# A change to a kernel

A Trainium2 kernel in raw Bass. Each change is traced through the code before it is run; then its result is given, and at the end why.

## The inputs

From the reference program:

~~~python
D_MODEL = 1024
BATCH = 1
SEQ = 512
DEPTH = 1
CTX_LEN = 256
GRID_W = 64
GLA_HEADS = 4
GLA_DK = 128
GLA_DV = 256
GLA_RANK = 16
GLA_TAU = 16.0
GLA_CHUNK = 64
GLA_QK = GLA_HEADS * GLA_DK
GLA_V = GLA_HEADS * GLA_DV
RET_HEADS = 4
RET_DK = 128
RET_DV = 256
RET_CHUNK = 128
RET_QK = RET_HEADS * RET_DK
RET_V = RET_HEADS * RET_DV
ROPE_BASE = 10000.0
N_GROUPS = 4
EXPERTS_PER_GROUP = 8
N_EXPERTS = N_GROUPS * EXPERTS_PER_GROUP
TOP_K = 2
EXPERT_FF = 256
MOE_BLOCK = 128
NORM_EPS = 1e-6
IN_SPLITS = (GLA_QK, GLA_QK, GLA_V, GLA_V, GLA_RANK, GLA_RANK,
             RET_QK, RET_QK, RET_V, RET_V, D_MODEL, D_MODEL)
IN_WIDTH = sum(IN_SPLITS)
PLE_DIM = 256
ROPE_THETA = 500000.0
EPS = 1e-6
NEG_INF = -1e30
MIX_WIDTH = D_MODEL
MLA_V_DIM = 64
MLA_NOPE_DIM = 64
MLA_ROPE_DIM = 32
MLA_QK_DIM = MLA_NOPE_DIM + MLA_ROPE_DIM
MLA_WIDTH = MIX_WIDTH // 2
MLA_HEADS = MLA_WIDTH // MLA_V_DIM
MLA_Q_RANK = 3 * D_MODEL // 8
MLA_KV_RANK = 4 * MLA_V_DIM
Q_BLOCK = 128
def setup_inputs(seed=0):
    out = dict(first_inputs(seed))
    for name, value in second_inputs(seed + 1).items():
        if name != "x":
            out[name + "_2"] = value
    return out
def setup_inputs(seed=0):
    import zlib
    import numpy as np
    out = dict(_drawn_inputs(seed))
    spreads = {}
    factors = {}
    for name, (base, spread) in spreads.items():
        noise = np.random.default_rng([zlib.crc32(name.encode()), seed]).standard_normal(out[name].shape)
        drawn = base * np.exp(spread * noise) if base else spread * noise
        out[name] = __import__('jax').numpy.asarray(drawn.astype(out[name].dtype))
    for name, factor in factors.items():
        out[name] = (out[name] * factor).astype(out[name].dtype)
    return out
~~~

## The kernel

This version passes the check below. Parts that the changes do not touch are left out, as marked.

~~~python
# ... lines 1 to 4 stand in the diff
F32 = mybir.dt.float32
U32 = mybir.dt.uint32
I32 = mybir.dt.int32
ALU = mybir.AluOpType
ACT = mybir.ActivationFunctionType
AX = mybir.AxisListType
P = 128
D = 1024
KD = D // P
S = 512
NT = S // P
CT = 256
NCT = CT // P
TOK = S + CT
NCH = TOK // P
WBLK = 512
# ... lines 21 to 33 left out
class Env:
    def __init__(self, nc, ctx, dram):
        self.nc, self.ctx, self.dram = nc, ctx, dram
        self.turns = [0] * 8
        self.tile_no = 0
        self.blocks = []
        self.block_tile = {}
        self.issued = 0
        self.used = 0
        self.shared = {}
        self.chained = 0
    def sb(self, name, shape, dt=F32):
        return self.ctx.enter_context(self.nc.sbuf_tensor(name, shape, dt))
    def sem(self, name):
        return self.ctx.enter_context(self.nc.semaphore(name))
    def again(self, name, n):
        if name not in self.shared:
            self.shared[name] = [self.sem(name), 0]
        sem, base = self.shared[name]
        self.shared[name][1] += n
        return sem, base
# ... lines 55 to 60 left out
    def tiles(self, n):
        return [self.tile() for _ in range(n)]
# ... lines 63 to 74 left out
def load_blocks(env, sp, ahead=2):
# ... lines 76 to 80 left out
        env.issued = b + 1
# ... lines 82 to 84 left out
class Chain:
    def __init__(self, env):
        self.env, self.sem = env, env.again("dve_chain", 0)[0]
    def __call__(self, eng, ins):
        ins.then_inc(self.sem, 1)
        self.env.chained += 1
        eng.wait_ge(self.sem, self.env.chained)
# ... lines 92 to 101 stand in the diff
def stage_modulation(env, rows):
    nc, dram = env.nc, env.dram
    tiles = env.tiles(12)
# ... lines 105 to 107 left out
    with ExitStack() as st:
        row = st.enter_context(nc.sbuf_tensor("ada_row", [2, 6 * D], F32))
# ... lines 110 to 113 left out
        with nc.Block() as block:
# ... lines 115 to 156 left out
            def _(pe):
# ... lines 158 to 174 left out
                for i, t in enumerate(t_bc):
                    bank_ready(env, pe, t)
                    at = (2 if i < 2 else 5) * D + (i % 2) * WBLK
# ... lines 178 to 183 left out
        self.env, self.src, self.nt, self.xn = env, src, nt, xn
# ... lines 185 to 188 left out
        self.inv_done, _ = env.again("norm_inv", 1)
# ... lines 190 to 208 left out
def stage_norm(env, name, src, parts, dst, store=None, made=None):
# ... lines 210 to 213 left out
        rows = made or NormRows(env, st, name, src, nt, st.enter_context(nc.sbuf_tensor(name + "_xn", [P, nt, D], F32)))
# ... lines 215 to 267 left out
    nc, dram = env.nc, env.dram
    hT = env.hT
# ... lines 270 to 276 left out
    for half in range(2):
        v_t.append([(t, env.tile()) for t in range(NCH)])
        b_v.append(env.take_block(v_t[half][-1][1]))
    lr_in, keep_set, e_done, ln_done, g_done, c_done = (
        env.sem(n) for n in ("lr_in", "keep_set", "gate_exp", "gate_ln", "gate_log", "gate_sum"))
# ... lines 282 to 285 left out
        gate = st.enter_context(nc.sbuf_tensor("gate_log", [P, 2 * H1, TOK], F32))
        ea = B.sum
        keep = st.enter_context(nc.sbuf_tensor("keep", [P, TOK], F32))
# ... lines 289 to 376 left out
    G = 1.0 / 16.0
# ... lines 378 to 390 left out
    arg_s, exp_s, mul_s, dec_s, zero_s, sq_s, rms_s, inv_s, nrm_s = (env.sem(n) for n in names)
    with ExitStack() as stk:
        T = lambda n, s: stk.enter_context(nc.sbuf_tensor("g_" + n, s, F32))
# ... lines 394 to 579 left out
    nc, hT = env.nc, env.hT
# ... lines 581 to 586 left out
    (mul_s, mul0), (y_s, _) = env.again("br_gated", KD), env.again("br_merged", 0 if first else KD)
    with ExitStack() as st:
        gate = st.enter_context(nc.sbuf_tensor(name + "_gate", [P, KD, S], F32))
# ... lines 590 to 640 left out
        rows = a.shape[0]
# ... lines 642 to 651 left out
    nc, hT, dram = env.nc, env.hT, env.dram
# ... lines 653 to 659 left out
    for half in range(2):
# ... lines 661 to 706 left out
def by_token(env, pe, t, n, w, i, lo=0):
# ... lines 708 to 713 left out
    nc, dram = env.nc, env.dram
# ... lines 715 to 717 left out
    in_s, kd_s, qd_s, bn_s, mv_s, rms_s, inv_s, nrm_s, o_s = (env.sem("rc_" + n) for n in (
        "in", "kd", "qd", "bn", "mv", "rms", "inv", "nrm", "o"))
    qdec_in = [env.sem(f"rc_qdec_in{i}") for i in range(2)]
    with ExitStack() as stk:
        T = lambda n, s: stk.enter_context(nc.sbuf_tensor("rc_" + n, s, F32))
# ... lines 723 to 869 left out
def stage_rownorm(env, name, dst, row_name, store=None, stored=None):
    nc = env.nc
    row_in, run16 = env.again("row_in", 16)
    sq_s, sq0 = env.again("row_sq", NT)
    rms_s, run = env.again("row_rms", 1)
    inv_s, _ = env.again("row_inv", 1)
# ... lines 876 to 878 left out
        row = st.enter_context(nc.sbuf_tensor(name + "_row", [P, D], F32))
# ... lines 880 to 914 left out
NE = NG * EPG
# ... lines 916 to 920 left out
PICKS = 2
EB = P // 2
LATER = (PICKS * S - PICKS) // EB + 1
NEB = NE + LATER
NB = NEB // 2
SLOT = 2
# ... lines 927 to 931 left out
    nc, dram = env.nc, env.dram
    t_lg, t_rank, t_rows = env.tile(), env.tile(), env.tile()
    in_s, exp_s, pair_s = (env.sem("rt_" + n) for n in ("in", "exp", "pair"))
    with ExitStack() as st:
        T = lambda n, s, d=F32: st.enter_context(nc.sbuf_tensor("rt_" + n, s, d))
        wr, br = T("w", [P, KD, NR]), T("b", [1, NR])
        idx = T("idx", [P, 2, NE])
        before, row_no, block_no = T("before", [P, P]), T("row_no", [P, ROWB]), T("block_no", [P, NB])
# ... lines 940 to 946 left out
        count, count_u, blocks, ends = T("count", [P, NE]), T("count_u", [P, NE], U32), T("blocks", [P, NE]), T("ends", [P, NE])
        starts, at = T("starts", [P, NE]), T("at", [P, NT, NE])
# ... lines 949 to 951 left out
        in_pair, place, unused = T("in_pair", [P, NB]), T("place", [P, NB]), T("unused", [P, NB])
        used, order_e = T("used", [P, LATER]), T("order_e", [P, NEB])
# ... lines 954 to 1089 left out
    nc, dram = env.nc, env.dram
    names = ("idx", "to", "rows_full", "xT_done", "gu_full", "silu_done", "hid_done", "hidT_full", "hidT_done", "dn_full", "y_done")
    idx_s, to_s, rows_full, xT_done, gu_full, silu_done, hid_done, hidT_full, hidT_done, dn_full, y_done = (
        env.sem("ex_" + n) for n in names)
# ... lines 1094 to 1098 left out
        T = lambda n, s, d=F32: st.enter_context(nc.sbuf_tensor("ex_" + n, s, d))
        idx, to = T("idx", [P, SLOT], U32), T("to", [P, SLOT], U32)
# ... lines 1101 to 1108 left out
        def after(i, s):
            return (i, s + 1) if s + 1 < SLOT else (i + 1, 0)
# ... lines 1111 to 1285 left out
    nc, dram = env.nc, env.dram
    got = [env.again(f"gathered{t}", 16 * PICKS)[0] for t in range(NT)]
# ... lines 1288 to 1292 left out
        T = lambda n, s: st.enter_context(nc.sbuf_tensor("es_" + n, s, F32))
# ... lines 1294 to 1345 left out
    nc, dram = env.nc, env.dram
# ... lines 1347 to 1397 left out
    nc, dram = env.nc, env.dram
# ... lines 1399 to 1407 left out
        T = lambda n, s: st.enter_context(nc.sbuf_tensor("le_" + n, s, F32))
# ... lines 1409 to 1487 left out
def stage_attention(env, M, o):
# ... lines 1489 to 1508 left out
    with ExitStack() as st:
        T = lambda n, s: st.enter_context(nc.sbuf_tensor("at_" + n, s, F32))
# ... lines 1511 to 1513 left out
        mx, nm, sums, inv = T("mx", [P, nu]), T("nm", [P, nu]), T("sums", [P, nu]), T("invs", [P, nu])
        with nc.Block() as block:
# ... lines 1516 to 1520 left out
            def _(v):
                v.wait_ge(mask_in, 16)
                for s in range(nu + 2):
                    if s < nu:
                        kind, hd, qt = units[s]
# ... lines 1526 to 1537 left out
                    if s >= 2:
                        u = s - 2
                        kind, hd, qt = units[u]
# ... lines 1541 to 1547 left out
            def _(act):
                for s in range(nu + 1):
                    if s < nu:
                        kind, hd, qt = units[s]
# ... lines 1552 to 1568 left out
            def _(pe):
                for s in range(nu + 2):
                    if s < nu:
                        kind, hd, qt = units[s]
# ... lines 1573 to 1588 left out
                    if s >= 2:
                        u = s - 2
                        kind, hd, qt = units[u]
# ... lines 1592 to 1604 left out
        T = lambda n, s: st.enter_context(nc.sbuf_tensor("mx_" + n, s, F32))
# ... lines 1606 to 1635 left out
PH = 8
PK = 128
HALF = 64
TK = 16
SLOTS = PH * TK
STAIRS = ((0, 1, 16, 0), (1, 3, 8, 16), (4, 4, 4, 40), (8, 8, 1, 56))
NCAND = 64
RING = 8
GT = 2
DT = NT - GT
DS = DT * P
PER = 2 * RING
TURNS = SLOTS // PER
STEP = 4
# ... lines 1650 to 1674 stand in the diff
        keys = T("keys", [P, PK])
        iota = T("iota", [P, TK])
        sc = T("sc", [P, 2, 2, PH, PK])
        rest = T("rest", [P, 2, PH, PK])
        v, ix, ixf = T("v", [P, 2, PH, TK]), T("ix", [P, 2, PH, TK], U32), T("ixf", [P, 2, PH, TK])
        cand, cand2 = T("cand", [P, PH, NCAND]), T("cand2", [P, PH, NCAND])
# ... lines 1681 to 1723 stand in the diff
            @block.tensor
            def _(pe):
                w = [block_view(env, pe, b) for b in blks]
                pe.wait_ge(in_s, 32)
# ... lines 1728 to 1743 left out
                def table(first, last):
                    for m in range(first, last):
                        tl = u_t[m]
                        pe.wait_ge(u_in[m % STEP], 16 * (m // STEP + 1))
                        project(env, pe, tl, env.ps[:, tl[0], 0:DS], u[:, m % STEP, :].rearrange("p (k i) -> p k i", k=KD), 0, P,
                                lambda k: env.hT[:, k, GT * P:S])
                queries(0)
# ... lines 1751 to 1760 stand in the diff
                    for hd, tl in enumerate(q_t[pair]):
                        product_done(env, act, tl)
                        nc.scalar.activation(qp[:, hd, 2 * pair * P:2 * (pair + 1) * P], env.ps[:, tl[0], 0:2 * P],
                                             ACT.Copy).then_inc(env.bank_free[tl[0]], 1)
                def key_scores(t):
                    if t >= 2:
                        act.wait_ge(top_s, t - 1)
# ... lines 1768 to 1774 left out
                def exponentials(t):
                    act.wait_ge(top_s, t + 1)
                    nc.scalar.activation(ex[:, t % 2], ex[:, t % 2], ACT.Exp).then_inc(exp_s, 1)
                def table(first, last):
                    for m in range(first, last):
                        if m >= STEP:
                            act.wait_ge(g_out[m % STEP], 16 * (m // STEP))
                        product_done(env, act, u_t[m])
                        nc.scalar.activation(g[:, m % STEP, :], env.ps[:, u_t[m][0], 0:DS], ACT.Gelu).then_inc(
                            env.bank_free[u_t[m][0]], 1)
                token_rows.on_scalar(act)
                queries(0)
# ... lines 1787 to 1810 stand in the diff
                    ve.wait_ge(exp_s, t + 1)
                    group(ve, [V.reduce_sum(sm[:, 0, :], ex[:, t % 2], axis=AX.X)])
                    group(ve, [V.reciprocal(sm[:, 1, :], sm[:, 0, :])])
                    group(ve, [V.tensor_tensor(gate[:, t, :].rearrange("p (h k) -> p h k", k=TK), ex[:, t % 2],
                                               sm[:, 1, :].unsqueeze(2).broadcast_to([P, PH, TK]), ALU.mult)])
                for t in range(NT):
# ... lines 1817 to 1846 left out
                    group(ve, [stt(place[:, 0], by4, -6.0, place[:, 0], ALU.add, ALU.max),
                               stt(runs[:, 1], runs[:, 0], 2.0, runs[:, 1], ALU.mult, ALU.max)])
# ... lines 1849 to 1878 stand in the diff
        env.sem("pd_" + n) for n in names)
    SCORE, OUT, CB, KT = [4, 5], [0, 1, 2, 3], [6, 7], [6, 7]
    u_blocks, v_blocks = dram["peer_uT"], dram["peer_v"].rearrange("(a b) d -> b a d", b=PK)
    uT = [env.wring[:, 0, s * D:(s + 1) * D] for s in range(STEP)]
    vr = [env.wring[:, 1, s * D:(s + 1) * D] for s in range(STEP)]
    def A(n):
        return env.hT[:, :, S + n * P:S + (n + 1) * P]
    def after(turn, s):
# ... lines 1887 to 1896 stand in the diff
        B = T("onehot", [P, 2, GRP, PB])
        C = T("coef_part", [P, 2, DS, PB])
        W = T("weighted", [P, 2, DS])
        with nc.Block() as block:
# ... lines 1901 to 1907 stand in the diff
                        sp.nop(nofuse=True)
# ... lines 1909 to 1915 stand in the diff
                        sp.nop(nofuse=True)
                        nc.sync.dma_start(uT[s], u_blocks[bass.ds(m, 1)].rearrange("o p n -> p (o n)")).then_inc(table_got[s], 16)
# ... lines 1918 to 1929 stand in the diff
                                                      ).then_inc(idx_s, 1)
                                pool.wait_ge(idx_s, 2 * (turn0 + i) + half + 1)
                                for r in range(RING):
                                    pool.wait_ge(used, n0 + r + 1)
                                    pool.nop(nofuse=True)
                                    nc.gpsimd.indirect_dma_start(
                                        ring[:, r, :], None, dram[table],
                                        bass.IndirectOffsetOnAxis(ap=idx[:, half, r:r + 1], axis=0)).then_inc(got[r], 16)
            @block.tensor
            def _(pe):
                def scores(turn, s):
                    pe.wait_ge(table_got[s], table0 + 32 * turn + 32)
                    for k in range(KD):
                        mm = nc.tensor.matmul(env.ps[:, SCORE[s % 2], 0:DS], uT[s][:, k * P:(k + 1) * P],
                                              env.hT[:, k, GT * P:S], start=(k == 0), stop=(k == KD - 1))
                    mm.then_inc(score_full, 1)
                def coefficients(part, i, s):
                    g = PB * part + STEP * i + s
                    pe.wait_ge(ab_done, 3 * g + 3)
                    pe.wait_ge(c_done, g + 1)
                    for j in range(GRP):
                        mm = nc.tensor.matmul(env.ps[:, CB[s % 2], j * PB:(j + 1) * PB], A(s % 2)[:, j, :], B[:, s % 2, j, :],
                                              start=True, stop=True)
                    mm.then_inc(c_full, 1)
                def outputs(turn, s, stop=False):
                    pe.wait_ge(w_done, STEP * turn + s + 1)
                    for n in range(2 * DT):
                        t, half = n // 2, n % 2
                        mm = nc.tensor.matmul(env.ps[:, OUT[n], :], W[:, s % 2, t * P:(t + 1) * P],
                                              vr[s][:, half * WBLK:(half + 1) * WBLK], start=False, stop=stop)
                    mm.then_inc(out_done, 1)
# ... lines 1961 to 1969 left out
                for b in OUT:
                    nc.tensor.matmul(env.ps[:, b, :], zeros[:], env.hT[:, 0, 0:S], start=True, stop=False)
                pe.wait_ge(keyT_done, 2)
# ... lines 1973 to 1989 stand in the diff
                        outputs(turn, s)
                for s in range(STEP):
                    if s + 1 < STEP:
                        scores(PARTS * TURNS - 1, s + 1)
                    outputs(PARTS * TURNS - 1, s, stop=(s + 1 == STEP))
            @block.scalar
            def _(act):
# ... lines 1997 to 2003 stand in the diff
                    act.wait_ge(c_full, 2 + PB * part + n + 1)
                    act.nop(nofuse=True)
                    nc.scalar.activation(C[:, part % 2, bass.ds(n * GRP, GRP), :],
# ... lines 2007 to 2012 stand in the diff
                nc.scalar.activation(keyT[:, 2, :], env.ps[:, KT[1], 0:DS], ACT.Copy).then_inc(keyT_done, 1)
# ... lines 2014 to 2037 stand in the diff
                    n = STEP * i + s
                    v.wait_ge(c_full, PB * part + n + 1)
                    g, ts = PB * part + n, bass.ds(n * GRP, GRP)
                    nc.vector.tensor_tensor(B[:, s % 2], iota[:, part * PB:(part + 1) * PB].unsqueeze(1).broadcast_to([P, GRP, PB]),
                                            keyT[:, 1, ts].unsqueeze(2).broadcast_to([P, GRP, PB]), ALU.is_equal).then_inc(ab_done, 1)
                    nc.vector.tensor_tensor(A(s % 2), iota[:].unsqueeze(1).broadcast_to([P, GRP, PK]),
                                            keyT[:, 0, ts].unsqueeze(2).broadcast_to([P, GRP, PK]), ALU.is_equal).then_inc(ab_done, 1)
                    v.wait_ge(ab_done, 3 * g + 1)
                    nc.vector.tensor_tensor(B[:, s % 2], B[:, s % 2], keyT[:, 2, ts].unsqueeze(2).broadcast_to([P, GRP, PB]),
# ... lines 2047 to 2124 stand in the diff
                    nc.vector.tensor_tensor(env.h[:, t, cs], env.h[:, t, cs], env.ps[:, OUT[n], :], ALU.add).then_inc(sum_s, 1)
def stage_embedding(env):
    nc, dram = env.nc, env.dram
    g_t = [env.tiles(NT) for _ in range(2)]
    blks = [env.take_block(t[-1]) for t in g_t]
    in_s, in0 = env.again("proj_in", 16)
    with ExitStack() as st:
        T = lambda n, s: st.enter_context(nc.sbuf_tensor("pl_" + n, s, F32))
        gate = T("gate", [P, NT, D])
# ... lines 2134 to 2162 left out
class Bufs:
    pass
# ... lines 2165 to 2182 left out
        env.hctx = tok.enter_context(nc.sbuf_tensor("ctx_tok", [P, NCT, D], F32))
        xn = tok.enter_context(nc.sbuf_tensor("mix_xn", [P, NT + NCT, D], F32))
        src = lambda t: env.h[:, t, :] if t < NT else env.hctx[:, t - NT, :]
        rows = NormRows(env, tok, "mix", src, NT + NCT, xn)
# ... lines 2187 to 2194 left out
        B.sum, B.tot = A("gla_sum", [P, 2 * H1, TOK]), A("gla_tot", [P, 2 * H1, NCH])
# ... lines 2196 to 2209 left out
def first_experts(env):
# ... lines 2211 to 2214 left out
    with ExitStack() as own:
        E = Bufs()
        E.weight = own.enter_context(nc.sbuf_tensor("pick_weight", [P, PICKS, NT], F32))
        E.pos = own.enter_context(nc.sbuf_tensor("pick_row", [P, PICKS, NT], U32))
        E.row_token = own.enter_context(nc.sbuf_tensor("row_token", [P, NB], U32))
        E.row_place = own.enter_context(nc.sbuf_tensor("row_place", [P, NB], U32))
        E.later_used = own.enter_context(nc.sbuf_tensor("later_used", [P, LATER], I32))
        E.block_expert = own.enter_context(nc.sbuf_tensor("block_expert", [P, NEB], I32))
        E.y_set = env.sem("y_set")
        stage_router(env, E)
        stage_experts(env, E)
        E.proj = own.enter_context(nc.sbuf_tensor("ple_proj", [P, NT, D], F32))
        proj_stored = stage_expert_sum(env, E)
        stage_rownorm(env, "fin1", env.h, "norm_final", stored=proj_stored)
def second_block(env):
# ... lines 2230 to 2233 left out
    with ExitStack() as own:
# ... lines 2235 to 2238 left out
        with nc.sbuf_tensor("mla_c", [P, NT, QR + KVR], F32) as c:
# ... lines 2240 to 2248 left out
    with ExitStack() as own:
        rows = own.enter_context(nc.sbuf_tensor("mem_rows", [P, GT, SLOTS], U32))
# ... lines 2251 to 2258 stand in the diff
def program(nc, dram):
    with ExitStack() as ctx:
        env = Env(nc, ctx, dram)
        env.ps = ctx.enter_context(nc.psum_tensor("ps", [P, 8, WBLK], F32))
        env.bank_full = [env.sem(f"bank_full{b}") for b in range(8)]
        env.bank_free = [env.sem(f"bank_free{b}") for b in range(8)]
        env.w_loaded = [env.sem(f"w_loaded{b}") for b in range(2)]
        env.const_in, env.const_set, env.x_in = env.sem("const_in"), env.sem("const_set"), env.sem("x_in")
        env.ident = env.sb("ident", [P, P])
        env.cols = env.sb("cols", [P, NCOL])
        env.ones = env.sb("ones", [P, P])
        env.eps = env.sb("eps", [P, 1])
        env.ada = env.sb("ada", [P, 48, 2])
        env.gain = env.sb("gain", [P, 3, 8])
        env.gates = env.sb("gates", [P, 2, D])
        env.hT = env.sb("hT", [P, KD, TOK])
        env.h = env.sb("h_tok", [P, NT, D])
        env.wring = env.sb("wring", [P, 2, KD * WBLK])
# ... lines 2277 to 2295 left out
def constants():
# ... lines 2297 to 2302 left out
    for half, pos in enumerate((np.repeat(np.arange(S // 64), 64), np.tile(np.arange(64), S // 64))):
        cs, sn = rope_table(pos, inv, 1)
        for part in range(2):
# ... lines 2306 to 2327 left out
    for name, rows, width, first, rot in (("mla", QH, QH, NOPE, ROT), ("dil", P, DH, 0, DH // 4)):
        half = rot // 2
# ... lines 2330 to 2342 left out
    count = sum(((q - k) % dil == 0) & (abs(q - k) <= win // 2) for win, dil in ((128, 1), (512, 4), (2048, 16)))
# ... lines 2344 to 2349 left out
    place = np.zeros((P, NB), f)
# ... lines 2351 to 2397 left out
def kernel(**inputs):
# ... lines 2399 to 2401 left out
    arrays, dram = {}, {}
    for n, v in layout(inputs).items():
        arrays["in_" + n] = np.ascontiguousarray(v)
        dram[n] = nc.dram_tensor("in_" + n, v.shape, mybir.dt.from_np(v.dtype), kind="ExternalInput").ap()
# ... lines 2406 to 2412 stand in the diff
    return r.results[0]["out"].reshape(1, S, D)
~~~

## The check

Each version is built for the chip and then run in the instruction-level simulator with its race detector on. The run must end, and the outputs must be finite and agree with the reference within bounds. A version can fail by a data race, a semaphore race, a deadlock, NaN or inf, wrong values, a read of memory that it has not written, or a refusal by the build. The simulator fills memory that was never written with NaN and refuses most reads of bytes that still belong to an earlier tile.

## Change 1, to the kernel above

~~~diff
--- before.py
+++ after.py
@@ -1,4 +1,5 @@
 from contextlib import ExitStack
+import itertools
 import numpy as np
 import concourse.bass as bass
 from concourse import mybir
@@ -92,10 +93,13 @@
 class Group:
     def __init__(self, env):
         self.env, self.sem = env, env.again("dve_chain", 0)[0]
-    def __call__(self, eng, steps):
+    def __call__(self, eng, steps, then=None):
         for ins in steps:
             ins.then_inc(self.sem, 1)
             self.env.chained += 1
+        if then is not None:
+            for _ in range(FILL):
+                then()
         eng.wait_ge(self.sem, self.env.chained)
 def col(env, name, j=0, n=1):
     return env.cols[:, COL0[name] + j:COL0[name] + j + n]
@@ -1650,25 +1654,26 @@
 PARTS = 2 * GT
 PB = PK // PARTS
 GRP = KD
-MIDDLE = PB * 5 // 8
-EARLY = PB
-LATE = (SLOTS - EARLY) * RING // PB
-def stage_memory_route(env, rows, pairs, gate, xg):
+AHEAD = PARTS - 1
+FIRST = AHEAD * PB
+TABLE = (8, 36, 66)
+FILL = 2
+def stage_memory_route(env, rows, pairs, gate, xg, G):
     nc, dram = env.nc, env.dram
     pair_tiles = lambda: env.tiles(PH)
     score_tiles = lambda: [[env.tile() for half in range(2)] for hg in range(2)]
     q_t, s_t = [pair_tiles()], [score_tiles(), score_tiles()]
     q_t.append(pair_tiles())
+    u_t = env.tiles(TABLE[0])
     s_t.append(score_tiles())
-    u_t = env.tiles(MIDDLE)
+    u_t += env.tiles(TABLE[1] - TABLE[0])
     s_t.append(score_tiles())
-    u_t += env.tiles(PB - MIDDLE)
+    u_t += env.tiles(FIRST - TABLE[1])
     blks = [env.take_block(q_t[1][3]), env.take_block(q_t[1][7])]
-    rounds = PB // STEP
+    rounds = FIRST // STEP
     u_in = [env.again(f"table_in{n}", 16 * rounds)[0] for n in range(STEP)]
     g_out = [env.sem(f"pk_g_out{n}") for n in range(STEP)]
-    in_s, top_s, exp_s, place_s, match_s = (env.sem("pk_" + n) for n in (
-        "in", "top", "exp", "place", "match"))
+    in_s, top_s, exp_s, rows_s = (env.sem("pk_" + n) for n in ("in", "top", "exp", "rows"))
     with ExitStack() as st:
         T = lambda n, s, d=F32: st.enter_context(nc.sbuf_tensor("pk_" + n, s, d))
         qp = T("qp", [P, PH, S])
@@ -1681,43 +1686,45 @@
         top, pos = T("top", [P, PH, TK]), T("pos", [P, PH, TK], U32)
         ab, abf = T("ab", [P, 2, PH, TK], U32), T("abf", [P, 2, PH, TK])
         posf, runs, place = T("posf", [P, PH, TK]), T("runs", [P, 3, PH, TK]), T("place", [P, 2, PH, TK])
-        eq = T("eq", [P, 2, PH * TK, TK])
+        eq = (env.hT[:, :, S:].rearrange("p h (k j) -> p h k j", j=TK), T("eq", [P, PH, TK, TK])[:])
         pick = T("pick", [P, 2, PH * TK])
         ex, sm = T("ex", [P, 2, PH, TK]), T("sm", [P, 2, PH])
-        u, g = T("u", [P, STEP, D]), T("g", [P, STEP, DS])
-        row = T("row", [P, D])
+        u, g = T("u", [P, STEP, D]), env.gates[:, 0, :].rearrange("p (n i) -> p n i", n=STEP)
+        row = env.gates[:, 1, :]
         token_rows = NormRows(env, st, "ffn2_rows", lambda t: env.h[:, t, :], GT, xg)
         row_in, row0 = env.again("row_in", 16)
         row_done, done0 = env.again("row_done", GT)
-        flat = [P, PH * TK, TK]
+        grid = [P, PH, TK, TK]
         def match(a):
-            return nc.vector.tensor_tensor(eq[:, a], iota[:].unsqueeze(1).broadcast_to(flat),
-                                           place[:, a].rearrange("p h k -> p (h k)").unsqueeze(2).broadcast_to(flat), ALU.is_equal)
-        def number(E, a):
-            by_head = eq[:, a].rearrange("p (h k) j -> p h k j", k=TK)
-            return E.tensor_tensor(by_head, by_head, ixf[:, a].unsqueeze(2).broadcast_to([P, PH, TK, TK]), ALU.mult)
+            return nc.vector.tensor_tensor(eq[a], iota[:].unsqueeze(1).unsqueeze(1).broadcast_to(grid),
+                                           place[:, a].unsqueeze(3).broadcast_to(grid), ALU.is_equal)
+        def number(a):
+            return nc.vector.tensor_tensor(eq[a], eq[a], ixf[:, a].unsqueeze(2).broadcast_to(grid), ALU.mult)
         with nc.Block() as block:
             @block.gpsimd
             def _(pool):
-                for t in range(NT):
-                    pool.wait_ge(place_s, t + 1)
-                    number(nc.gpsimd, 1).then_inc(match_s, 1)
+                pool.wait_ge(rows_s, 1)
+                for n in range(SLOTS):
+                    if n >= RING:
+                        pool.wait_ge(G.used, n - RING + 1)
+                    nc.gpsimd.indirect_dma_start(G.ring[:, n % RING, :], None, dram["peer_u"], bass.IndirectOffsetOnAxis(
+                        ap=rows[:, 0, n:n + 1], axis=0)).then_inc(G.got[n % RING], 16)
             @block.sync
             def _(sp):
                 nc.sync.dma_start(keys[:], dram["peer_keys"]).then_inc(in_s, 16)
                 nc.sync.dma_start(iota[:], dram["iota16"]).then_inc(in_s, 16)
-                nc.sync.dma_start(row[:], dram["g_ffn_row"].broadcast_to([P, D])).then_inc(row_in, 16)
+                nc.sync.dma_start(row, dram["g_ffn_row"].broadcast_to([P, D])).then_inc(row_in, 16)
                 load_blocks(env, sp, 0)
                 def store(m):
                     evacuated(env, sp, u_t[m])
                     nc.sync.dma_start(dram["g_dram"][m], g[:, m % STEP, :]).then_inc(g_out[m % STEP], 16)
-                for m in range(PB):
+                for m in range(FIRST):
                     if m >= STEP:
                         product_done(env, sp, u_t[m - STEP])
                     nc.sync.dma_start(u[:, m % STEP, :], dram["peer_uT"][m]).then_inc(u_in[m % STEP], 16)
                     if m >= STEP:
                         store(m - STEP)
-                for m in range(PB - STEP, PB):
+                for m in range(FIRST - STEP, FIRST):
                     store(m)
                 for n in range(STEP):
                     sp.wait_ge(g_out[n], 16 * rounds)
@@ -1751,10 +1758,11 @@
                 key_scores(0)
                 key_scores(1)
                 queries(1)
+                table(0, TABLE[0])
                 key_scores(2)
-                table(0, MIDDLE)
+                table(TABLE[0], TABLE[1])
                 key_scores(3)
-                table(MIDDLE, PB)
+                table(TABLE[1], FIRST)
             @block.scalar
             def _(act):
                 def queries(pair):
@@ -1787,24 +1795,35 @@
                 key_scores(0)
                 key_scores(1)
                 queries(1)
+                table(0, TABLE[0])
                 exponentials(0)
                 key_scores(2)
-                table(0, MIDDLE // 2)
+                table(TABLE[0], TABLE[1])
                 exponentials(1)
-                table(MIDDLE // 2, MIDDLE)
                 key_scores(3)
+                table(TABLE[1], TABLE[2])
                 exponentials(2)
-                table(MIDDLE, PB)
+                table(TABLE[2], FIRST)
                 exponentials(3)
             @block.vector
             def _(ve):
                 V = nc.vector
-                group = Group(env)
+                chain = Group(env)
+                dots = itertools.count()
+                def dot():
+                    n = next(dots)
+                    if n < SLOTS:
+                        ve.wait_ge(G.got[n % RING], G.got0[n % RING] + 16 * (n // RING) + 16)
+                        V.tensor_tensor_reduce(G.ring[:, n % RING, :], G.ring[:, n % RING, :], xg[:, 0, :], 1.0, 0.0,
+                                               ALU.mult, ALU.add, G.coef[:, n:n + 1]).then_inc(G.used, 1)
+                def group(eng, steps):
+                    chain(eng, steps, dot if gathering else None)
+                gathering = False
                 token_rows.on_vector(ve)
                 ve.wait_ge(token_rows.done, token_rows.done0 + GT)
                 ve.wait_ge(row_in, row0 + 16)
                 for t in range(GT):
-                    V.tensor_tensor(xg[:, t, :], xg[:, t, :], row[:], ALU.mult).then_inc(row_done, 1)
+                    V.tensor_tensor(xg[:, t, :], xg[:, t, :], row, ALU.mult).then_inc(row_done, 1)
                 ve.wait_ge(in_s, 32)
                 halves = [(half, hd) for half in range(2) for hd in range(PH)]
                 def finish(t):
@@ -1849,30 +1868,32 @@
                     group(ve, [stt(place[:, 0], posf[:], -48.0, place[:, 0], ALU.add, ALU.max),
                                stt(runs[:, 2], runs[:, 1], 4.0, runs[:, 2], ALU.mult, ALU.max)])
                     group(ve, [V.tensor_tensor(place[:, 1], posf[:], runs[:, 2], ALU.subtract)])
-                    match(1).then_inc(place_s, 1)
-                    group(ve, [match(0)])
-                    group(ve, [number(V, 0)])
-                    ve.wait_ge(match_s, t + 1)
-                    group(ve, [V.reduce_sum(pick[:, a, :], eq[:, a], axis=AX.X) for a in range(2)])
+                    group(ve, [match(a) for a in range(2)])
+                    group(ve, [number(a) for a in range(2)])
+                    group(ve, [V.reduce_sum(pick[:, a, :].rearrange('p (h k) -> p h k', k=TK), eq[a], axis=AX.X) for a in range(2)])
                     if t < GT:
                         group(ve, [V.scalar_tensor_tensor(pick[:, 0, :], pick[:, 0, :], float(PK), pick[:, 1, :],
                                                           ALU.mult, ALU.add)])
                         group(ve, [V.tensor_copy(rows[:, t, :], pick[:, 0, :])])
+                        if t == 0:
+                            ve.sem_inc(rows_s, 1)
+                            gathering = True
                     else:
                         group(ve, [V.tensor_copy(pairs[:, t - GT], pick[:])])
                     if t >= 1:
                         finish(t - 1)
                 finish(NT - 1)
-def stage_memory(env, rows, pairs, gate, xg):
+                for _ in range(SLOTS):
+                    dot()
+def stage_memory(env, rows, pairs, gate, xg, G):
     nc, dram = env.nc, env.dram
-    assert PB == TURNS * STEP == DS // GRP and PER % STEP == 0 and EARLY // RING + PB // RING == TURNS
-    got, got0 = zip(*(env.again(f"gathered{r}", 16 * 2 * GT * SLOTS // RING) for r in range(RING)))
+    assert PB == TURNS * STEP == DS // GRP
+    got, got0, used, ring, coef = G.got, G.got0, G.used, G.ring, G.coef
     table_got, table0 = [], 0
     for n in range(STEP):
         sem, table0 = env.again(f"table_in{n}", 32 * PK // STEP)
         table_got.append(sem)
-    used, idx_s, dot_s, act_s, coef_s, sum_s = (env.sem("pm_" + n) for n in (
-        "used", "idx", "dot", "gelu", "coef", "sum"))
+    idx_s, dot_s, act_s, coef_s, sum_s = (env.sem("pm_" + n) for n in ("idx", "dot", "gelu", "coef", "sum"))
     names = ("const", "zero", "keyT_full", "keyT_done", "score_full", "gelu_done", "w_done", "out_done", "ab_done",
              "c_full", "c_done")
     const_in, zero_s, keyT_full, keyT_done, score_full, gelu_done, w_done, out_done, ab_done, c_full, c_done = (
@@ -1887,10 +1908,8 @@
         return (turn, s + 1) if s + 1 < STEP else (turn + 1, 0)
     with ExitStack() as st:
         T = lambda n, s, d=F32: st.enter_context(nc.sbuf_tensor("pm_" + n, s, d))
-        ring = T("ring", [P, RING, D])
         idx = T("idxs", [P, 2, RING], U32)
-        dots = T("dots", [P, LATE])
-        coef = T("coefs", [P, SLOTS])
+        dots = T("dots", [P, 5 * RING])
         acc = T("acc", [P, 2, D])
         iota, zeros = T("iota", [P, PK]), T("zeros", [P, P])
         keyT = T("keyT", [P, 3, DS])
@@ -1901,7 +1920,7 @@
             @block.sync
             def _(sp):
                 nc.sync.dma_start(iota[:], dram["row_numbers"]).then_inc(const_in, 16)
-                with sp.Fori(0, TURNS) as i:
+                with sp.Fori(0, AHEAD * TURNS) as i:
                     for s in range(STEP):
                         m = STEP * i + s
                         sp.wait_ge(out_done, STEP - 1 + m)
@@ -1909,7 +1928,7 @@
                         nc.sync.dma_start(W[:, s % 2, :], dram["g_dram"][bass.ds(m, 1)].rearrange("o p n -> p (o n)")
                                           ).then_inc(table_got[s], 16)
                         nc.sync.dma_start(vr[s], v_blocks[bass.ds(m, 1)].rearrange("o p n -> p (o n)")).then_inc(table_got[s], 16)
-                with sp.Fori(TURNS, PARTS * TURNS) as i:
+                with sp.Fori(AHEAD * TURNS, PARTS * TURNS) as i:
                     for s in range(STEP):
                         m = STEP * i + s
                         sp.wait_ge(out_done, m + 1)
@@ -1918,12 +1937,11 @@
                         nc.sync.dma_start(vr[s], v_blocks[bass.ds(m, 1)].rearrange("o p n -> p (o n)")).then_inc(table_got[s], 16)
             @block.gpsimd
             def _(pool):
-                for t in range(GT):
-                    for ph, table in enumerate(("peer_u", "peer_v")):
-                        turn0 = (2 * t + ph) * TURNS
+                for ph, (t, table) in enumerate(((0, "peer_v"), (1, "peer_u"), (1, "peer_v"))):
+                        turn0 = ph * TURNS
                         with pool.Fori(0, TURNS) as i:
                             for half in range(2):
-                                n0 = (turn0 + i) * PER + half * RING
+                                n0 = SLOTS - RING + (turn0 + i) * PER + half * RING
                                 pool.wait_ge(used, n0 + 1)
                                 pool.nop(nofuse=True)
                                 nc.gpsimd.tensor_copy(idx[:, half, :], rows[:, t, bass.ds(i * PER + half * RING, RING)]
@@ -1973,17 +1991,12 @@
                 with pe.Fori(0, TURNS) as i:
                     for s in range(STEP):
                         coefficients(0, i, s)
-                with pe.Fori(0, TURNS) as i:
-                    for s in range(STEP):
-                        outputs(i, s)
-                        coefficients(1, i, s)
-                scores(TURNS, 0)
-                for part in range(1, PARTS - 1):
+                for part in range(AHEAD):
                     with pe.Fori(0, TURNS) as i:
                         for s in range(STEP):
-                            scores(*after(part * TURNS + i, s))
                             outputs(part * TURNS + i, s)
                             coefficients(part + 1, i, s)
+                scores(AHEAD * TURNS, 0)
                 with pe.Fori((PARTS - 1) * TURNS, PARTS * TURNS - 1) as turn:
                     for s in range(STEP):
                         scores(*after(turn, s))
@@ -1997,7 +2010,7 @@
                 def gelu(turn, s):
                     m = STEP * turn + s
                     act.wait_ge(out_done, STEP + m - 1)
-                    act.wait_ge(score_full, m - PB + 1)
+                    act.wait_ge(score_full, m - FIRST + 1)
                     nc.scalar.activation(W[:, s % 2, :], env.ps[:, SCORE[s % 2], 0:DS], ACT.Gelu).then_inc(gelu_done, 1)
                 def keep(part, i, s):
                     n = STEP * i + s
@@ -2007,6 +2020,7 @@
                                          env.ps[:, CB[s % 2], 0:GRP * PB].rearrange("p (t m) -> p t m", t=GRP),
                                          ACT.Copy).then_inc(c_done, 1)
                 act.sem_inc(c_done, 2)
+                nc.scalar.activation(coef[:], coef[:], ACT.Gelu).then_inc(act_s, 1)
                 act.wait_ge(keyT_full, 2)
                 nc.scalar.activation(keyT[:, 0:2, :], env.ps[:, KT[0], :].rearrange("p (k t) -> p k t", k=2),
                                      ACT.Copy).then_inc(keyT_done, 1)
@@ -2014,24 +2028,20 @@
                 with act.Fori(0, TURNS) as i:
                     for s in range(STEP):
                         keep(0, i, s)
-                for part in range(PARTS):
-                    if 1 <= part < PARTS - 1:
+                for part in range(AHEAD):
+                    if part:
                         act.wait_ge(w_done, PB * part)
-                    last = part == PARTS - 1
-                    with act.Fori(0, TURNS - 1 if last else TURNS) as i:
+                    with act.Fori(0, TURNS) as i:
                         for s in range(STEP):
-                            if part:
-                                gelu(*after(part * TURNS + i, s))
-                            if not last:
-                                keep(part + 1, i, s)
-                    if part == 0:
-                        gelu(TURNS, 0)
-                    if last:
-                        for s in range(1, STEP):
-                            gelu(PARTS * TURNS - 1, s)
-                    if part % 2 == 0:
-                        act.wait_ge(dot_s, 1 + (part // 2 + 1) * TURNS)
-                        nc.scalar.activation(coef[:], coef[:], ACT.Gelu).then_inc(act_s, 1)
+                            keep(part + 1, i, s)
+                gelu(AHEAD * TURNS, 0)
+                act.wait_ge(dot_s, 5)
+                nc.scalar.activation(coef[:], coef[:], ACT.Gelu).then_inc(act_s, 1)
+                with act.Fori(AHEAD * TURNS, PARTS * TURNS - 1) as turn:
+                    for s in range(STEP):
+                        gelu(*after(turn, s))
+                for s in range(1, STEP):
+                    gelu(PARTS * TURNS - 1, s)
             @block.vector
             def _(v):
                 def one_hot(part, i, s):
@@ -2047,78 +2057,79 @@
                                             ALU.mult).then_inc(ab_done, 1)
                 def weigh(part, i, s):
                     n = STEP * i + s
-                    if part == 0:
-                        v.wait_ge(table_got[s], table0 + 32 * i + 32)
+                    if part < AHEAD:
+                        v.wait_ge(table_got[s], table0 + 32 * (part * TURNS + i) + 32)
                     else:
-                        v.wait_ge(gelu_done, PB * (part - 1) + n + 1)
+                        v.wait_ge(gelu_done, n + 1)
                     nc.vector.tensor_tensor(W[:, s % 2, :], W[:, s % 2, :], C[:, part % 2, :, bass.ds(n, 1)].rearrange("p t o -> p (t o)"),
                                             ALU.mult).then_inc(w_done, 1)
-                v.sem_inc(used, RING)
                 v.sem_inc(dot_s, 1)
                 nc.vector.memset(zeros[:], 0.0).then_inc(zero_s, 1)
                 v.wait_ge(const_in, 16)
                 v.wait_ge(keyT_done, 2)
-                def dot(t, fills, n):
-                    r = n % RING
-                    v.wait_ge(got[r], got0[r] + 16 * (fills + n // RING) + 16)
-                    nc.vector.tensor_tensor_reduce(ring[:, r, :], ring[:, r, :], xg[:, t, :], 1.0, 0.0,
+                def dot(k, k0, n):
+                    r = (k0 + n) % RING
+                    v.wait_ge(got[r], got0[r] + 16 * ((k0 + n) // RING + k) + 16)
+                    nc.vector.tensor_tensor_reduce(ring[:, r, :], ring[:, r, :], xg[:, 1, :], 1.0, 0.0,
                                                    ALU.mult, ALU.add, dots[:, n:n + 1]).then_inc(used, 1)
-                def keep_dots(fills, at, n):
-                    v.wait_ge(used, RING * (fills + 1) + n)
-                    nc.vector.tensor_copy(coef[:, bass.ds(at, n)], dots[:, 0:n]).then_inc(dot_s, 1)
-                with v.Fori(0, EARLY // RING) as i:
-                    v.wait_ge(dot_s, i + 1)
-                    for n in range(RING):
-                        one_hot(0, RING // STEP * i + n // STEP, n % STEP)
-                        dot(0, i, n)
-                    keep_dots(i, i * RING, RING)
-                v.wait_ge(c_done, 2 + PB)
-                with v.Fori(0, PB // RING) as i:
-                    fills = EARLY // RING + LATE // RING * i
-                    v.wait_ge(dot_s, EARLY // RING + i + 1)
-                    for n in range(LATE):
-                        m = n // (LATE // RING)
-                        if n % (LATE // RING) == 0:
-                            weigh(0, RING // STEP * i + m // STEP, m % STEP)
-                            one_hot(1, RING // STEP * i + m // STEP, m % STEP)
-                        dot(0, fills, n)
-                    keep_dots(fills, EARLY + i * LATE, LATE)
-                for t in range(GT):
-                    turn0 = 2 * t * TURNS
-                    if t >= 1:
-                        v.wait_ge(c_done, 2 + PB * (2 * t + 1))
-                        with v.Fori(0, TURNS) as i:
-                            v.wait_ge(dot_s, t * TURNS + i + 1)
-                            for n in range(PER):
-                                if n % (PER // STEP) == 0:
-                                    weigh(2 * t, i, n // (PER // STEP))
-                                    one_hot(2 * t + 1, i, n // (PER // STEP))
-                                dot(t, 2 * (turn0 + i), n)
-                            keep_dots(2 * (turn0 + i), i * PER, PER)
+                def add(k, k0, at, n):
+                    r = (k0 + n) % RING
+                    v.wait_ge(got[r], got0[r] + 16 * ((k0 + n) // RING + k) + 16)
+                    v.wait_ge(used, k0 + RING * k + n - 1)
+                    nc.vector.scalar_tensor_tensor(acc[:, n % 2, :], ring[:, r, :], coef[:, bass.ds(at + RING * k + n, 1)],
+                                                   acc[:, n % 2, :], ALU.mult, ALU.add).then_inc(used, 1)
+                def keep_dots(k, k0, at, n):
+                    v.wait_ge(used, k0 + RING * k + n)
+                    nc.vector.tensor_copy(coef[:, bass.ds(at + RING * k, n)], dots[:, 0:n]).then_inc(dot_s, 1)
+                def coefficients(t):
                     v.wait_ge(act_s, t + 1)
                     nc.vector.tensor_tensor(coef[:], coef[:], gate[:, t, :], ALU.mult).then_inc(coef_s, 1)
                     if t >= 1:
                         v.wait_ge(sum_s, 2 * t)
                     nc.vector.memset(acc[:], 0.0).then_inc(coef_s, 1)
                     v.wait_ge(coef_s, 2 * (t + 1))
-                    v.wait_ge(c_done, 2 + PB * (2 * t + 2))
-                    turn1 = turn0 + TURNS
-                    with v.Fori(0, TURNS) as i:
-                        for n in range(PER):
-                            r = n % RING
-                            if n % (PER // STEP) == 0:
-                                weigh(2 * t + 1, i, n // (PER // STEP))
-                                if t + 1 < GT:
-                                    one_hot(2 * t + 2, i, n // (PER // STEP))
-                            v.wait_ge(got[r], got0[r] + 32 * (turn1 + i) + 16 * (n // RING) + 16)
-                            v.wait_ge(used, RING + (turn1 + i) * PER + n - 1)
-                            nc.vector.scalar_tensor_tensor(acc[:, n % 2, :], ring[:, r, :], coef[:, bass.ds(i * PER + n, 1)],
-                                                           acc[:, n % 2, :], ALU.mult, ALU.add).then_inc(used, 1)
-                    v.wait_ge(used, RING + (turn1 + TURNS) * PER)
+                def sums(t, total):
+                    v.wait_ge(used, total)
                     for half in range(2):
                         if half:
                             v.wait_ge(sum_s, 2 * t + 1)
                         nc.vector.tensor_tensor(env.h[:, t, :], env.h[:, t, :], acc[:, half, :], ALU.add).then_inc(sum_s, 1)
+                def dense(part, i, s):
+                    weigh(part, i, s)
+                    if part + 1 < PARTS:
+                        one_hot(part + 1, i, s)
+                def adding(part, turn0, turns, unroll, per, k0, at):
+                    with v.Fori(0, turns // unroll) as i:
+                        for n in range(unroll * per):
+                            if n % (per // STEP) == 0:
+                                q = n // (per // STEP)
+                                dense(part, turn0 + unroll * i + q // STEP, q % STEP)
+                            add(unroll * per // RING * i, k0, at, n)
+                coefficients(0)
+                with v.Fori(0, TURNS) as i:
+                    for s in range(STEP):
+                        one_hot(0, i, s)
+                v.wait_ge(c_done, 2 + PB)
+                adding(0, 0, TURNS, 2, 12, SLOTS, 0)
+                v.wait_ge(c_done, 2 + 2 * PB)
+                adding(1, 0, TURNS // 2, 2, 8, SLOTS + 96, 96)
+                sums(0, 2 * SLOTS)
+                def dotting(part, turn0, turns, unroll, total, k0, at, kept):
+                    with v.Fori(0, turns // unroll) as i:
+                        v.wait_ge(dot_s, kept + i)
+                        blocks = unroll * STEP
+                        for q in range(blocks):
+                            dense(part, turn0 + unroll * i + q // STEP, q % STEP)
+                            for n in range(q * total // blocks, (q + 1) * total // blocks):
+                                dot(total // RING * i, k0, n)
+                        keep_dots(total // RING * i, k0, at, total)
+                dotting(1, TURNS // 2, TURNS // 2, 2, 24, 2 * SLOTS, 0, 1)
+                v.wait_ge(c_done, 2 + 3 * PB)
+                dotting(2, 0, TURNS, 4, 40, 2 * SLOTS + 48, 48, 3)
+                coefficients(1)
+                v.wait_ge(c_done, 2 + 4 * PB)
+                adding(3, 0, TURNS, 1, PER, 3 * SLOTS, 0)
+                sums(1, 4 * SLOTS)
                 v.wait_ge(out_done, STEP + PK)
                 for n in range(2 * DT):
                     t, cs = GT + n // 2, slice((n % 2) * WBLK, (n % 2 + 1) * WBLK)
@@ -2251,8 +2262,13 @@
         pairs = own.enter_context(nc.sbuf_tensor("mem_pairs", [P, DT, 2, SLOTS], F32))
         gate = own.enter_context(nc.sbuf_tensor("mem_gate", [P, NT, SLOTS], F32))
         xg = own.enter_context(nc.sbuf_tensor("mem_x", [P, GT, D], F32))
-        stage_memory_route(env, rows, pairs, gate, xg)
-        stage_memory(env, rows, pairs, gate, xg)
+        G = Bufs()
+        G.ring = own.enter_context(nc.sbuf_tensor("mem_ring", [P, RING, D], F32))
+        G.coef = own.enter_context(nc.sbuf_tensor("mem_coef", [P, SLOTS], F32))
+        G.used = env.sem("mem_used")
+        G.got, G.got0 = zip(*(env.again(f"gathered{r}", 16 * 2 * GT * SLOTS // RING) for r in range(RING)))
+        stage_memory_route(env, rows, pairs, gate, xg, G)
+        stage_memory(env, rows, pairs, gate, xg, G)
     stage_norm(env, "ple", tok, [(0, NT, gain("g_ple"), None)], env.hT)
     stage_embedding(env)
     stage_rownorm(env, "fin2", env.h, "g_final_row", env.dram["out"])
@@ -2406,7 +2422,7 @@
     dram["out"] = nc.dram_tensor("out", (S, D), F32, kind="ExternalOutput").ap()
     dram["xn_dram"] = nc.dram_tensor("xn_dram_out", (S, D), F32, kind="ExternalOutput").ap()
     dram["p_dram"] = nc.dram_tensor("p_dram_out", (S, D), F32, kind="ExternalOutput").ap()
-    dram["g_dram"] = nc.dram_tensor("g_dram_out", (PB, P, DS), F32, kind="ExternalOutput").ap()
+    dram["g_dram"] = nc.dram_tensor("g_dram_out", (FIRST, P, DS), F32, kind="ExternalOutput").ap()
     dram["y_dram"] = nc.dram_tensor("y_dram_out", (NB * ROWB, D), F32, kind="ExternalOutput").ap()
     program(nc, dram)
     r = run(nc, [arrays], core_ids=[0])
~~~

### Trace

1. Hunks in order.
- `itertools` import.
- `Group.__call__` gains `then`, called FILL=2 times between the increments and the chain wait.
- Constants: PB=128/4=32, AHEAD=3, FIRST=96, TABLE=(8,36,66). MIDDLE, EARLY and LATE go.
- Route: `u_t` grows to 96 tiles. `place_s` and `match_s` go and `rows_s` comes. `eq[0]` moves to `hT[:, :, S:]`, `g` and `row` to `env.gates`. Pool now gathers `peer_u` for token tile 0 into `G.ring`. PE and ACT interleave the table differently. DVE runs dots between groups, into `G.coef`.
- `stage_memory`: `ring`, `coef`, `used`, `got` come from G, `dots` is 40 wide, and the loops of SP, Pool, PE, ACT and DVE are rebalanced.
- Caller allocates G. `g_dram` becomes 96 blocks.

2. Space. Route adds ring 32768 and coef 512, and drops 8192 (eq), 4096 (g), 4096 (row). Bytes of the printed names:
- Fixed: ident 512, ones 512, eps 4, ada 384, gain 96, gates 8192, hT 24576, h 16384, wring 32768 = 83428, plus `cols`.
- Own: rows 1024, pairs 2048, gate 2048, xg 8192, ring 32768, coef 512 = 46592.
- Route: qp 16384, keys 512, iota 64, sc 16384, rest 8192, v/ix/ixf 3072, cands 4096, top/pos 1024, ab/abf 2048, posf/runs/place 3072, eq 8192, pick 1024, ex/sm 1088, u 16384 = 81536. The sum is 211556, plus `cols` and NormRows' scratch.
- Memory stage: idx 64, dots 160, acc 8192, iota and zeros 1024, keyT 3072, B 2048, C 65536, W 2048 = 82144. The sum is 212164 plus `cols`, only 64 above the passing version.
- The Trainium skill's SBUF page gives about 208 KiB, 212992. The route is 608 below the memory stage before scratch. NormRows keeps its big rows in `xg`, so its scratch is presumably a few words, though its lines are left out. Tight, with no overflow shown.

3. Tile order. Allocation: q0, s0, s1, q1, u[0:8], s2, u[8:36], s3, u[36:96]. PE: queries(0), scores 0 and 1, queries(1), table(0,8), scores 2, table(8,36), scores 3, table(36,96). ACT drains in the same order, with exponentials between. These match.

4. Can the exponentials jam? `exponentials(1)` waits top_s 2, which needs the scores of tile 1, drained long before. `exponentials(2)` needs scores 2, drained before table(8,36). `exponentials(3)` comes after scores 3. `finish(0)` runs in t=1 on exp_s 1. No cycle.

5. Moved buffers. `eq[0]` is hT columns 512..767, 8×256, split k=16, j=16. PE reads `GT * P:S` for the table, and the queries fill `qp` of width S, so the columns are disjoint. `match` writes all of eq before `number` reads it, with a group wait between. All operands are partition plus three dims, as the old `number` had, and DVE may take them from SBUF. gates[:,0] splits 4×256=STEP×DS; gates[:,1] is filled by DMA before `row_in` passes. Later readers of the gates would be in unseen lines; the printed later stages name none.

6. Route gathers. `rows_s` rises after the group holding `tensor_copy(rows[:, t, :])` has been waited for. Pool n=0..7 issue freely. n=8 waits used 1, which dot 0 posts; n=127 waits used 120. Dot n waits got0+16*(n//8)+16: 16 for n=0, 32 for n=8, 256 for n=127. Slot n+8 is issued only after dot n, so no two fills share a count. rows[:,1] is written later at other bytes. The trailing `for _ in range(SLOTS)` completes all dots; used ends at 128.

7. Is `xg[:, 0]` complete when a dot reads it? Its multiply posts row_done, and any wait on it is left out. Many later DVE instructions on the chain semaphore are waited for first, and the skill calls the DVE queue strict FIFO. Those waits sit between write and read, so the stale-read window is gone. Inside `Group`, `steps` are already issued and a dot touches only ring, xg and coef, so no group result is read early.

8. Does ACT see the last coef columns? The first Gelu on `coef` in the next Block has no wait on used. The passing code ends a Block on unwaited `env.h` adds that the next norm reads, so its Block end must already order such writes.

9. Pool in `stage_memory`: n0=120+16*(turn0+i)+8*half. First trip: fill index 128, waits 121..128, and used is already 128. Last: turn0+i=23, half=1, n0=496, r=7 waits 504 for fill 511, meaning 503 is consumed. Correct. Idx slot: wait n0+1 covers the gathers two halves earlier. idx_s runs 1..48.

10. DVE counts.
- `adding(0,0,8,2,12,128,0)`: 4 trips of 24 = 96; q is 0..7, k=3i, coef 24i+n.
- `adding(1,0,4,2,8,224,96)`: 2 trips of 16 = 32, ending at 256, which `sums(0, 256)` awaits.
- `dotting(1,4,4,2,24,256,0,1)`: 48 dots. `dotting(2,0,8,4,40,304,48,3)`: 80 dots, split 2 or 3 per block. Total 128; coef starts 0, 24, 48, 88.
- `adding(3,...,384,0)`: 8×16=128, ending at 512.
- All k0 are multiples of 8. A middle add, N=152 (i=1, n=0): got fill (128//8)+3=19, wait 16*19+16; used wait 128+24-1=151, so 150 is finished and the same acc half is safe.
- dot_s: 1, then 2, 3, 4, 5. Each trip waits for the previous copy before overwriting `dots`; ACT waits 5 before the second Gelu. Old coef readers finished at used 256.

11. Dense pipeline. SP m=0..95 waits out_done 3+m; base 4 means m-2 is consumed, freeing W. ACT's m=96 waits 99, with 94 consumed, and score_full 1. The route fills table_in by 16×24=384, so table0=384; block 95 waits 384+32*23+32=1152. ACT keep(2) into C[0] waits w_done 32 and keep(3) into C[1] waits 64; weigh of part 0 reads C[0], of part 1 C[1]. DVE waits c_done 34, 66, 98, 130 before weighing each part.

12. Cycle at the part-3 handover? PE `scores(24,0)` follows outputs(95), which needs weigh(95) only. ACT gelu(96), then dot_s 5, which DVE reaches in dotting(2) needing of ACT only the keeps queued ahead of gelu(96). DVE then awaits act_s 2. ACT goes on with gelu 97..127, each gated by outputs m-2. PE issues scores(m+1) before outputs(m), after outputs(m-1), whose weigh followed gelu(m-1), so the SCORE bank is free. No cycle.

13. `sums` and `coefficients(1)`: acc is cleared after sum_s 2. Semaphores: pk_place, pk_match and pm_used go; pk_rows and mem_used come. got reserves 1024 each: 64 fills of 16. g_dram has 96 blocks, last index 95.

14. Weighing. No fault appears in the printed lines. The residual risks are space in route, unseen uses of the gates, and the unseen row_done wait. The riskiest new access is the early gather into `G.ring` beside the DVE dots, closed by `pool.wait_ge(G.used, n - RING + 1)` and the dot's wait on `G.got`. The forecast is a pass.

Verdict before the run: it passes the check (chance of passing: 82 in 100).

### Result

The version passed the check. It also gave the right result on a Trainium2 chip.

## Why change 1 passed

A near version deadlocked:

~~~text
DeadlockException: Deadlock detected!
simulate(): machine quiescent with 7 timeline(s) still parked — deadlock:
  Core 0: DVE waits for ACT, ACT waits for PE, PE waits for DVE.
  The program has branches, so an instruction said to be still to come may never run.
  Core 0: DVE is stuck at I-13509 (TensorTensor, kernel.py:2086): pm_gelu (Sem238) is 0 and must be >= 1. ACT I-13227 (Activation, kernel.py:2030) would add 1, but comes 18 instructions after I-13172, where ACT is stuck; 1 more instruction would add to it.
[cut]
~~~

From that version to this one:

~~~diff
--- before.py
+++ after.py
@@ -2021,4 +2021,5 @@
                                          ACT.Copy).then_inc(c_done, 1)
                 act.sem_inc(c_done, 2)
+                nc.scalar.activation(coef[:], coef[:], ACT.Gelu).then_inc(act_s, 1)
                 act.wait_ge(keyT_full, 2)
                 nc.scalar.activation(keyT[:, 0:2, :], env.ps[:, KT[0], :].rearrange("p (k t) -> p k t", k=2),
@@ -2028,5 +2029,4 @@
                     for s in range(STEP):
                         keep(0, i, s)
-                nc.scalar.activation(coef[:], coef[:], ACT.Gelu).then_inc(act_s, 1)
                 for part in range(AHEAD):
                     if part:
~~~

The easiest place to break was the start of `stage_memory`. DVE now calls `coefficients(0)` before its first `one_hot(0, i, s)` loop, and `coefficients(0)` begins with `v.wait_ge(act_s, t + 1)`, that is `act_s` at 1.

ACT's `keep(0, i, s)` waits for `c_full`. PE raises `c_full` to what `keep` needs only after `pe.wait_ge(ab_done, 3 * g + 3)`, and DVE's one-hots raise `ab_done`. So the Gelu that gives `act_s` its 1 must not stand behind any `keep`.

Here it stands right after `act.sem_inc(c_done, 2)`, before even `act.wait_ge(keyT_full, 2)`. It needs no wait on `dot_s`, because the route's closing `for _ in range(SLOTS): dot()` has issued every dot of token tile 0 in the Block before. That the Block's end makes those writes complete for ACT is inferred, as in step 8.

The near version had the same line after the `keep(0, i, s)` loop. Its message shows the ring: DVE I-13509, a TensorTensor, sees `pm_gelu` at 0 and needs 1. ACT I-13227 would add it, but comes 18 instructions after I-13172, where ACT is stuck. ACT waits for PE, and PE for DVE. That I-13172 is the `c_full` wait in `keep` is likely; the message does not name it. The rule, that an engine cannot pass its own unmet wait, comes from the code and the message.

The trace in hindsight. The trace still missed the place that mattered most. Step 12 looked for a cycle only at the part-3 handover, and step 4 only in the route; step 8 asked whether the first Gelu sees the last `coef` columns, not whether DVE's wait for it closes a ring. `coefficients(0)` waiting for `act_s` 1 ahead of the one-hots was never traced.

Steps 9 to 11 recount correctly: 504 for fill 511, 48 index copies, 1152 for block 95. Step 2 (`cols`, NormRows scratch), step 5 (other uses of the gates), step 7 (`row_done`) and step 11 (base 4 of `out_done`) rested on left-out lines. Step 8 inferred the Block's end from the passing code. The pass and the chip run settle space and show no harm from the rest.

To carry over. When a rebalanced schedule moves a cross-engine wait to the front of one engine's stream, find the instruction that meets it and check that nothing queued ahead of it on its own engine needs work the waiting engine has not yet issued.
